# A change to a kernel

A Trainium2 kernel in raw Bass. Each change is traced through the code before it is run; then its result is given, and at the end why.

## The inputs

From the reference program:

~~~python
D_MODEL = 1024
BATCH = 1
SEQ = 1024
DEPTH = 1
N_MIXERS = 2
EPS = 1e-6
ATT_Q_HEADS = 16
ATT_KV_HEADS = 4
ATT_GROUP = ATT_Q_HEADS // ATT_KV_HEADS
ATT_HEAD_DIM = 64
WINDOW = 128
ATT_BLOCK = 128
REL_BUCKETS = 32
REL_MAX_DIST = 128
RET_HEADS = 4
RET_QK_DIM = D_MODEL // RET_HEADS
RET_V_DIM = 2 * RET_QK_DIM
RET_CHUNK = 128
ROPE_BASE = 10000.0
FFN_HIDDEN = -(-8 * D_MODEL // (3 * 256)) * 256
CHUNK = 64
N_MOD = 6
M_HEADS = 4
M_QK_DIM = 128
M_V_DIM = 256
M_QK_WIDTH = M_HEADS * M_QK_DIM
M_V_WIDTH = M_HEADS * M_V_DIM
CONV_WIDTH = 4
A_HEADS = 8
Q_LORA = 384
KV_LORA = 256
QK_NOPE = 128
QK_ROPE = 64
V_HEAD = 128
A_V_WIDTH = A_HEADS * V_HEAD
ROPE_THETA = 10000.0
Q_BLOCK = 128
N_BRANCHES = 2
IN_SIZES = (M_QK_WIDTH, M_QK_WIDTH, M_V_WIDTH, M_V_WIDTH, M_HEADS, M_HEADS,
            Q_LORA, KV_LORA, QK_ROPE, N_BRANCHES * D_MODEL)
D_IN = sum(IN_SIZES)
IN_SPLIT_POINTS = tuple(sum(IN_SIZES[:i + 1]) for i in range(len(IN_SIZES) - 1))
N_GROUPS = 4
def setup_inputs(seed=0):
    out = dict(first_inputs(seed))
    for name, value in second_inputs(seed + 1).items():
        if name != "x":
            out[name + "_2"] = value
    return out
def setup_inputs(seed=0):
    import zlib
    import numpy as np
    out = dict(_drawn_inputs(seed))
    spreads = {}
    factors = {'att_sink': 64.0,
     'mix_norm_pre': 3.931,
     'mix_norm_post': 2.864,
     'ffn_norm_pre': 2.675,
     'ffn_norm_post': 3.423,
     'mod_b_2': 3.458,
     'norm1_g_2': 8.0,
     'conv_b_2': 8.0,
     'igate_b_2': 64.0,
     'fgate_b_2': 7.545,
     'q_norm_g_2': 8.0,
     'kv_norm_g_2': 8.0,
     'w_uq_2': 3.751,
     'norm2_g_2': 5.39,
     'b_group_2': 7.762,
     'b_router_2': 8.0,
     'final_norm_g_2': 7.517}
    for name, (base, spread) in spreads.items():
        noise = np.random.default_rng([zlib.crc32(name.encode()), seed]).standard_normal(out[name].shape)
        drawn = base * np.exp(spread * noise) if base else spread * noise
        out[name] = __import__('jax').numpy.asarray(drawn.astype(out[name].dtype))
    for name, factor in factors.items():
        out[name] = (out[name] * factor).astype(out[name].dtype)
    return out
~~~

## The kernel

This version passes the check below. Parts that the changes do not touch are left out, as marked.

~~~python
from contextlib import ExitStack
import numpy as np
import concourse.bass as bass
from concourse import mybir
F32 = mybir.dt.float32
F32R = mybir.dt.float32r
I32 = mybir.dt.int32
U32 = mybir.dt.uint32
ACT = mybir.ActivationFunctionType
ALU = mybir.AluOpType
AX = mybir.AxisListType
P = 128
D = 1024
KD = D // P
# ... lines 15 to 19 left out
KF = FFN // P
KIB = 1024
BASE = 16512
X_AT = BASE
A_AT = X_AT + 32 * KIB
B_AT = A_AT + 64 * KIB
W_AT = B_AT + 64 * KIB
C_AT = W_AT + 24 * KIB
FREE_AT = C_AT + 4 * KIB
# ... lines 29 to 43 left out
    def place(self, name, shape, dt, at):
        return self.nc.alloc_sbuf_tensor_at(name, shape, dt, offset=at)
# ... lines 46 to 56 left out
        hi = self.place(name + "_w_hi", [P, 2, kw], F32R, at)
        lo = self.place(name + "_w_lo", [P, 2, kw], F32R, at + 8 * kw)
# ... lines 59 to 63 left out
class FirstWeights:
    def __init__(self, chip, name, w_dram, kw, hi, lo, raw=None):
        self.chip, self.w_dram, self.hi, self.lo = chip, w_dram, hi, lo
        self.raw = chip.place(name + "_first_raw", [P, kw], F32, FREE_AT + 5 * KIB)[:] if raw is None else raw
        self.arrived, self.hi_made = chip.sem(name + "_arrived"), chip.sem(name + "_first_hi")
    def end_sp(self, sp):
        sp.dma_start(self.raw, self.w_dram[0, :, :]).then_inc(self.arrived, 16)
# ... lines 71 to 73 left out
    def end_dve(self, dve):
# ... lines 75 to 79 left out
class NextProduct:
    EARLY = 6
    def __init__(self, chip, name, w_dram, w, halves, early=EARLY):
        self.early = early
        self.nc, self.w_dram, self.halves = chip.nc, w_dram, halves
        self.raw, self.hi, self.lo = (t[:, 0, :] for t in w)
        self.arrived, self.hi_made, self.lo_made = (chip.sem(f"{name}_next_{x}") for x in ("arrived", "hi_made", "lo_made"))
    def on_sp(self, sp):
        sp.dma_start(self.raw, self.w_dram[0, :, :]).then_inc(self.arrived, 16)
    def on_act(self, act):
# ... lines 90 to 96 left out
    def on_dve(self, dve):
        self.halves.subtract(dve, range(0, self.early))
class LaterModulation:
    TILES, SPLIT = 8, 5
    def __init__(self, chip, name, w_dram, cond_at, mod_at, places, cols=384, slots=1):
        self.chip, self.w_dram, self.cond_at, self.mod_at, self.COLS, self.slots = chip, w_dram, cond_at, mod_at, cols, slots
# ... lines 103 to 108 left out
        self.w_in = [chip.sem(f"{name}_w_in{u}") for u in range(slots)]
        self.summed, self.turned = (chip.sem(f"{name}_{x}") for x in ("summed", "turned"))
    def on_sp(self, sp, j, u):
        t = 2 * j + u
        sp.wait_ge(self.summed, KD * t + KD)
        if self.slots == 2:
            sp.dma_start(self.w[u][:].rearrange("p k n -> p (k n)"),
                         self.w_dram[ds(t), :, :].rearrange("s p n -> p (s n)")).then_inc(self.w_in[u], 16)
            return
        cut = self.SPLIT * self.COLS
        for w, part in zip(self.w, (slice(0, cut), slice(cut, KD * self.COLS))):
            sp.dma_start(w[:].rearrange("p k n -> p (k n)"),
                         self.w_dram[ds(t), :, part].rearrange("s p n -> p (s n)")).then_inc(self.w_in[0], 16)
    def start_sp(self, sp):
        sp.sem_inc(self.summed, KD * self.slots)
    def start_pe(self, pe):
        pe.sem_inc(self.turned, 2)
    def on_dve(self, dve, j, u):
        t = 2 * j + u
        made = KD * t + KD * self.slots
        acc = self.acc[u][:]
        if self.slots == 2:
            dve.wait_ge(self.w_in[u], 16 * j + 16)
        else:
            dve.wait_ge(self.w_in[0], 32 * t + 32)
        dve.wait_ge(self.turned, t + 1)
        for k in range(KD):
            if self.slots == 2:
                w = self.w[u][:, k, :]
            else:
                w = self.w[0][:, k, :] if k < self.SPLIT else self.w[1][:, k - self.SPLIT, :]
            c = self.chip.act_c[:, self.cond_at + k:self.cond_at + k + 1]
            if k == 0:
                dve.tensor_scalar(acc, w, c, None, ALU.mult).then_inc(self.summed, 1)
            else:
                dve.wait_ge(self.summed, made + k)
                dve.scalar_tensor_tensor(acc, w, c, acc, ALU.mult, ALU.add).then_inc(self.summed, 1)
    def turn(self, pe, t, slot):
        pe.wait_ge(self.summed, KD * t + KD + KD * self.slots)
# ... lines 148 to 152 left out
    def on_pe(self, pe, j, u):
# ... lines 154 to 160 left out
    def end_pe(self, pe):
        self.turn(pe, self.TILES - 1, 1)
    def end_dve(self, dve):
# ... lines 164 to 167 left out
def rstd_steps(chip, name, width, n, bank, summed, out):
# ... lines 169 to 171 left out
    def on_dve(dve):
        dve.wait_ge(root, 1)
        nc.vector.reciprocal(out[:], out[:]).then_inc(done, 1)
        dve.wait_ge(done, 1)
    def on_act(act):
# ... lines 177 to 179 left out
def norm_modulate(chip, name, xs, n_k, n, load_x=None, update=None, gain=None, scale_col=None, shift_col=None,
# ... lines 181 to 187 left out
    coef = chip.place(name + "_coef", [P, KD], F32, FREE_AT + 13 * KIB + 128)
# ... lines 189 to 205 left out
        engine.tensor_tensor(lo[:, k, :], full(k), hi[:, k, :].bitcast(F32), ALU.subtract).then_inc(q["lo"], 1)
# ... lines 207 to 210 left out
    with nc.Block() as block:
        @block.sync
        def _(sp):
            if beside:
                beside[0](sp)
            if load_x is not None:
                for u in range(4):
                    sp.dma_start(xs[:, 2 * u:2 * u + 2, :], load_x[:, 2 * u:2 * u + 2, :]).then_inc(x_in[u], 16)
# ... lines 219 to 276 left out
                    nc.vector.tensor_copy(coef[:, 0:n_k], gain).then_inc(q["coef"], 1)
# ... lines 278 to 280 left out
                    nc.vector.tensor_tensor(coef[:], chip.mod[:, y_gate[0]:y_gate[0] + KD], y_gate[1], ALU.mult).then_inc(q["coef"], 1)
# ... lines 282 to 321 left out
def gemm(chip, name, w_dram, n_m, n_k, hi, lo, n, banks_read, on_act=None, on_dve=None, on_pool=None,
         on_sp=None, on_pe=None, start=None, end=None, chunks=1, raw_at=None, halves=None, unroll=False, w=None, ahead=None,
         following=None, first_sp=None, second_sp=None):
    nc = chip.nc
    start, end = start or {}, end or {}
# ... lines 327 to 341 left out
    def pairs(engine, body, unroll=False):
# ... lines 343 to 352 left out
    with nc.Block() as block:
        @block.sync
        def _(sp):
# ... lines 356 to 361 left out
            def load(s, slot):
                sp.wait_ge(hi_made, s + 1)
                sp.wait_ge(lo_made, s + 1)
                sp.dma_start(w_raw[:, slot, :], w_dram[ds(s), :, :].rearrange("m p n -> p (m n)")).then_inc(w_in[slot], 16)
# ... lines 366 to 522 left out
def project(chip, name, w_dram, n_k, hi, lo, n, y, acc, post_gain, gate_col, chunks=1, raw_at=None, load_x=None, beside=None, halves=None,
            spill=None, other=None, w=None, unroll=False, first_sp=None, second_sp=None, following=None):
    nc = chip.nc
    sq = [chip.place(f"{name}_sq{u}", [P, n], F32, FREE_AT + (5 + 4 * u) * KIB) for u in range(2)]
    coef = chip.place(name + "_coef", [P, KD], F32, FREE_AT + 13 * KIB + 256)
    squared, added, copied, coef_made = (chip.sem(f"{name}_{x}") for x in ("squared", "added", "copied", "coef_made"))
    x_in = chip.sem(name + "_x_in")
    def start_sp(sp):
        sp.sem_inc(copied, 2)
        if beside:
            beside.start_sp(sp)
# ... lines 534 to 536 left out
    def end_dve(dve):
        dve.wait_ge(squared, KD + 1)
# ... lines 539 to 542 left out
    def end_pe(pe):
# ... lines 544 to 551 left out
    def on_pe(pe, j, u):
# ... lines 553 to 556 left out
    def end_sp(sp):
        if load_x is not None:
            sp.dma_start(chip.x[:], load_x).then_inc(x_in, 16)
            sp.wait_ge(x_in, 16)
    def start_act(act):
        if gate_col is not None:
            act.wait_ge(coef_made, 1)
    def on_act(act, j, u, sums, used, done):
        if following and 2 * j + u == KD - 1:
            act.wait_ge(used, done - 1)
            following.on_act(act)
        act.wait_ge(used, done)
        act.wait_ge(added, 2 * j + u + 1)
        nc.scalar.activation(sq[u][:], sums, ACT.Square).then_inc(squared, 1)
        if gate_col is None:
            nc.scalar.copy(tile_of(y, 2 * j + u), sums).then_inc(copied, 1)
        elif spill is None:
            nc.scalar.activation(tile_of(y, 2 * j + u), sums, ACT.Identity, scale=coef[:, ds(2 * j + u)]).then_inc(copied, 1)
        else:
            if j >= 1:
                act.wait_ge(y_sent[u], 16 * j)
            nc.scalar.activation(y_ring[u][:], sums, ACT.Identity, scale=coef[:, ds(2 * j + u)]).then_inc(copied, 1)
            act.wait_ge(copied, 2 * j + u + 3)
            act.dma_start(spill[2 * j + u, :, :], y_ring[u][:]).then_inc(y_sent[u], 16)
        if other:
            other.on_act(act, 2 * j + u)
    def start_dve(dve):
        if gate_col is not None:
            nc.vector.tensor_tensor(coef[:], chip.mod[:, gate_col:gate_col + KD], post_gain, ALU.mult).then_inc(coef_made, 1)
        nc.vector.memset(acc[:], 0.0).then_inc(added, 1)
        nc.vector.memset(sq[1][:], 0.0).then_inc(squared, 1)
    def on_dve(dve, j, u, sums, used, done):
        if beside:
            beside.on_dve(nc.vector, j, u)
        if following and 2 * j + u == KD - 1:
            following.on_dve(dve)
        dve.wait_ge(squared, 2 * j + u + 1)
        dve.wait_ge(added, 2 * j + u + 1)
        nc.vector.tensor_tensor(acc[:], acc[:], sq[1 - u][:], ALU.add).then_inc(added, 1)
        if other:
            other.on_dve(dve, 2 * j + u)
    gemm(chip, name, w_dram, KD, n_k, hi, lo, n, lambda pe, j, u: pe.wait_ge(copied, 2 * j + u + 1),
         on_act=on_act, on_dve=on_dve, on_sp=beside and beside.on_sp, on_pe=on_pe,
         start={"act": start_act, "dve": start_dve, "sp": start_sp, "pe": start_pe},
         end={"sp": end_sp, "dve": end_dve, "pe": end_pe, "act": end_act},
         chunks=chunks, raw_at=raw_at, halves=halves, unroll=unroll or other is not None, w=w, following=following, second_sp=second_sp, first_sp=first_sp)
class Sevenths:
    EARLY = 7
    G_AT = A_AT + 32 * KIB
    FIRST_ORDER = ("gate_a", "gate_b")
    ORDER = ("sum2", "sum1", "sum3", "sum4", "up_b")
    def __init__(self, chip, w_dram, w_out_dram, w_out, y, y_acc, x_dram, g_dram, m2_dram, s0_dram):
        self.chip, self.nc, self.w_dram, self.y, self.y_acc, self.x_dram = chip, chip.nc, w_dram, y, y_acc, x_dram
        self.g_dram, self.m2_dram, self.s0_dram = g_dram, m2_dram, s0_dram
        place = chip.place
# ... lines 612 to 636 left out
        self.coef = place("fi_coef", [P, 2, KD], F32, FREE_AT + 18 * KIB)
        self.sq = two("sq", B_AT + 60 * KIB)
        self.sq_sum = place("fi_sq_sum", [P, HALF], F32, B_AT + 58 * KIB)
        self.w_out = w_out
# ... lines 641 to 671 left out
    def on_sp(self, sp, early):
        q = self.q
        def load_first(j):
            sp.dma_start(self.first_raw[j % 2][:].rearrange("p a n -> p (a n)"), self.w_dram[2 * j, :, :]).then_inc(self.first_in[j % 2], 16)
        def load(j):
            sp.dma_start(self.raw[j % 2][:].rearrange("p m a n -> p m (a n)"),
                         self.w_dram[2 * j:2 * j + 2, :, :].rearrange("m p n -> p m n")).then_inc(self.raw_in[j % 2], 16)
# ... lines 679 to 709 left out
        for j in range(KF - 1):
# ... lines 711 to 719 left out
            if j == 4:
                early.load(sp, lambda: sp.wait_ge(q["out_lo"], 1), (0,))
        return store
    def on_pe(self, pe):
        q, chip, mm_ = self.q, self.chip, self.nc.tensor.matmul
# ... lines 725 to 743 left out
        for half in range(2):
            mm_(chip.psum[:, 1 + half, :], chip.ones[:], self.y_acc[:, half * HALF:(half + 1) * HALF], start=True, stop=True)\
                .then_inc(q["y_summed"], 1)
        for k in range(KD):
            pe.wait_ge(q["squared"], k + 1)
            mm_(chip.psum[:, 3, :], chip.ones[:], self.sq[k % 2][:], start=(k == 0), stop=(k == KD - 1)).then_inc(q["used"], 1)
# ... lines 750 to 782 left out
    def on_act(self, act, early):
        q, nc, chip = self.q, self.nc, self.chip
# ... lines 785 to 845 left out
        for half in range(2):
            act.wait_ge(q["y_summed"], half + 1)
# ... lines 848 to 851 left out
        for k in range(KD):
# ... lines 853 to 855 left out
            act.activation(self.sq[k % 2][:], self.x(k, 0), ACT.Square).then_inc(q["squared"], 1)
# ... lines 857 to 862 left out
        for n in range(2 * KF + 1):
# ... lines 864 to 873 left out
            if 2 <= n <= 9:
                k = n - 2
                act.wait_ge(q["x_new"], KD + k + 1)
                if k == 0:
                    act.activation(self.sq_sum[:], self.x(0, 1), ACT.Square).then_inc(q["squared"], 1)
                else:
                    if k >= 3:
                        act.wait_ge(q["added"], k - 2)
                    act.activation(self.sq[k % 2][:], self.x(k, 1), ACT.Square).then_inc(q["squared"], 1)
# ... lines 883 to 891 left out
        for j in range(KF):
# ... lines 893 to 905 left out
            if j == 2:
                act.wait_ge(q["out_in"], 16)
                nc.scalar.copy(self.w_out[1][:, 0, :], self.out_raw[:]).then_inc(q["out_hi"], 1)
    def on_dve(self, dve, early):
        q, v, chip = self.q, self.nc.vector, self.chip
# ... lines 911 to 924 left out
        def update(k, half):
            n = 2 * KD * half + k
            if k >= 2:
                dve.wait_ge(q["x_new"], KD * half + k - 1)
# ... lines 929 to 931 left out
            v.tensor_tensor(self.x(k, half), self.x(k, half), self.t[k % 2][:], ALU.add).then_inc(q["x_new"], 1)
        def scaled(k, half):
            if k >= 2:
                dve.wait_ge(q["full_made"], KD * half + k - 1)
            v.tensor_tensor(self.t[k % 2][:], self.x(k, half), self.rstd[:], ALU.mult).then_inc(q["t_made"], 1)
# ... lines 937 to 1003 left out
        for n in range(2 * KF):
# ... lines 1005 to 1012 left out
            elif n <= 10:
                if n <= 8:
                    update(n - 1, 1)
                if n >= 4:
                    k = n - 3
                    dve.wait_ge(q["squared"], KD + k + 1)
                    if k >= 2:
                        dve.wait_ge(q["added"], k - 1)
                    v.tensor_tensor(self.sq_sum[:], self.sq_sum[:], self.sq[k % 2][:], ALU.add).then_inc(q["added"], 1)
# ... lines 1022 to 1091 left out
    def run(self, early):
        q = self.q
        with self.nc.Block() as block:
            @block.sync
            def _(sp):
# ... lines 1097 to 1101 left out
                early.load(sp, lambda: sp.wait_ge(early.lo_made, self.EARLY), (4,))
# ... lines 1103 to 1112 left out
class LoadTiles:
    def __init__(self, tiles, free, until):
        self.tiles, self.free, self.until = tiles, free, until
    def on_act(self, act, m):
        if 1 <= m <= len(self.tiles.tiles):
            self.tiles.load(act, lambda: act.wait_ge(self.free, self.until), (m - 1,))
    def on_dve(self, dve, m):
        pass
    def on_pe(self, pe, m):
        pass
class UpdateAndNorm:
    def __init__(self, chip, acc, y_dram, gain, scale_col, shift_col, x_dram):
        self.chip, self.acc, self.y_dram, self.gain, self.scale_col, self.shift_col, self.x_dram = \
            chip, acc, y_dram, gain, scale_col, shift_col, x_dram
        self.rstd = chip.place("un_rstd", [P, HALF], F32, FREE_AT + 2 * KIB)
        self.coef = chip.place("un_coef", [P, KD], F32, FREE_AT + 4 * KIB)
# ... lines 1129 to 1131 left out
        self.y_summed, self.y_root, self.y_inverted, self.y_scaled, self.x_new, self.squared, self.added, self.summed, self.root, \
            self.inverted, self.t_made, self.x_sent, self.x_in = \
            (chip.sem("un_" + s) for s in ("y_summed", "y_root", "y_inverted", "y_scaled", "x_new", "squared", "added", "summed", "root",
# ... lines 1135 to 1138 left out
    def load_x(self, sp):
        sp.dma_start(self.chip.x[:], self.x_dram).then_inc(self.x_in, 16)
    def load_y(self, act, k):
        if k >= 2:
            act.wait_ge(self.y_scaled, k - 1)
        act.dma_start(self.ring[k % 2][:], self.y_dram[k, :, :]).then_inc(self.y_in[k % 2], 16)
    def on_act(self, act, m):
# ... lines 1146 to 1156 left out
        elif m <= 4:
# ... lines 1158 to 1160 left out
            for n in (2 * m - 6, 2 * m - 5):
                if n >= 1:
                    act.wait_ge(self.added, 2 * n - 1)
                for u in range(2):
                    act.activation(self.ring[u][:], self.x(2 * n + u), ACT.Square).then_inc(self.squared, 1)
# ... lines 1166 to 1168 left out
    def on_dve(self, dve, m):
# ... lines 1170 to 1184 left out
        elif m <= 4:
            for n in (2 * m - 6, 2 * m - 5):
                dve.wait_ge(self.squared, 2 * n + 2)
# ... lines 1188 to 1206 left out
    def on_pe(self, pe, m):
# ... lines 1208 to 1214 left out
class LastNorm:
# ... lines 1216 to 1220 left out
        self.chip, self.y, self.y_acc, self.gain, self.scale_col, self.shift_col = chip, y, y_acc, gain, scale_col, shift_col
        self.hi, self.lo, self.x_dram = hi, lo, x_dram
# ... lines 1223 to 1226 left out
        self.sq = [chip.place(f"ln_sq{u}", [P, HALF], F32, B_AT + (56 + 2 * u) * KIB) for u in range(4)]
        self.coef = chip.place("ln_coef", [P, KD], F32, FREE_AT + 12 * KIB)
# ... lines 1229 to 1232 left out
    def x(self, k, half=1):
# ... lines 1234 to 1236 left out
    def first_pair(self, pe, w_hi, w_lo, hi, lo, w_lo_made, used):
        chip, mm_ = self.chip, self.chip.nc.tensor.matmul
# ... lines 1239 to 1254 left out
        for k in range(KD):
            pe.wait_ge(self.squared, k + 1)
            mm_(chip.psum[:, 5, :], chip.ones[:], self.sq[k % 4][:], start=(k == 0), stop=(k == KD - 1)).then_inc(self.used, 1)
# ... lines 1258 to 1262 left out
    def on_act(self, act, split):
        chip = self.chip
# ... lines 1265 to 1274 left out
        for k in range(KD):
# ... lines 1276 to 1278 left out
            act.activation(self.sq[k % 4][:], self.x(k), ACT.Square).then_inc(self.squared, 1)
# ... lines 1280 to 1292 left out
    def on_dve(self, dve, split_first):
        chip, v = self.chip, self.chip.nc.vector
# ... lines 1295 to 1330 left out
def ffn(chip, w_in_dram, w_out_dram, mod_w_dram, att_y, att_acc, y_dram, x_dram, g_dram, m2_dram, s0_dram):
    w_out = chip.weights_in_turns("ffo", KF // 2 * P, A_AT + 16 * KIB)
    g = [chip.place(f"ff{h}_g", [P, KF, 2, HALF], F32R, A_AT + 32 * KIB) for h in range(2)]
    acc = [chip.place(f"ff{h}_yacc", [P, HALF], F32, FREE_AT + (14 + 2 * h) * KIB) for h in range(2)]
    y = chip.place("ff1_y", [P, KD, HALF], F32, A_AT)
    gate_up = Sevenths(chip, w_in_dram, w_out_dram, w_out, att_y, att_acc, x_dram, g_dram, m2_dram, s0_dram)
    first = TileHalves(chip, "ff0g", g_dram[0], gate_up.g_sent[0],
                       ((range(0, 3), A_AT + 56 * KIB), (range(3, 7), A_AT), (range(7, 11), A_AT + 8 * KIB), (range(11, 15), X_AT + 16 * KIB),
                        (range(15, 19), A_AT), (range(19, 21), X_AT + 24 * KIB), (range(21, 22), X_AT + 28 * KIB)),
                       g[0][:, :, 0, :], g[0][:, :, 1, :], first=Sevenths.EARLY, between=11)
    gate_up.run(first)
# ... lines 1342 to 1359 stand in the diff
BAND = 3 * P
BIG = -8.0e30
def token_major(chip, pe, a_hi, a_lo, w_hi, w_lo, n_k, width, before, summed, bank=0):
    nc = chip.nc
    for n in range(NB):
        before(n)
        for k in range(n_k):
            for p3, (a, w) in enumerate(((a_hi, w_hi), (a_hi, w_lo), (a_lo, w_hi))):
                mm = nc.tensor.matmul(chip.psum[:, bank + n % 2, 0:width], a[:, k, n * P:(n + 1) * P],
                                      w[:, k * width:(k + 1) * width], start=(k == 0 and p3 == 0),
                                      stop=(k == n_k - 1 and p3 == 2))
        mm.then_inc(summed, 1)
class BandWeights:
    KW = KD * P
    TILES = 3 * 4
    def __init__(self, chip, w_dram):
        self.nc, self.w_dram = chip.nc, w_dram
        self.raw = chip.place("ba_raw", [P, 2, self.KW], F32, B_AT + 24 * KIB)
        self.hi = [chip.place(f"ba_w_hi{u}", [P, self.KW], F32R, W_AT + 8 * u * KIB) for u in range(2)]
        self.lo = [chip.place(f"ba_w_lo{u}", [P, self.KW], F32R, W_AT + (16 + 4 * u) * KIB) for u in range(2)]
        self.w_in = [chip.sem(f"ba_w_in{u}") for u in range(2)]
        self.hi_made, self.lo_made = chip.sem("ba_hi_made"), chip.sem("ba_lo_made")
    def load(self, sp, s):
        if s >= 2:
            sp.wait_ge(self.lo_made, s - 1)
        sp.dma_start(self.raw[:, s % 2, :], self.w_dram[s, :, :]).then_inc(self.w_in[s % 2], 16)
# ... lines 1386 to 1392 left out
def opening(chip, A, h_hi, h_lo, v, bias, bias_table_dram, weights):
# ... lines 1394 to 1407 left out
    coef = chip.place("op_coef", [P, KD], F32, FREE_AT + 16 * KIB + 128)
# ... lines 1409 to 1421 left out
    def half(a, n):
# ... lines 1423 to 1425 left out
    with nc.Block() as block:
        @block.sync
        def _(sp):
            sp.dma_start(cond[:], A["conds"]).then_inc(q["cond_in"], 16)
# ... lines 1430 to 1432 left out
            sp.dma_start(v_raw[:], A["band_wv"]).then_inc(q["wv_in"], 16)
# ... lines 1434 to 1438 left out
            sp.dma_start(chip.mod_bias[:], A["mod_b"]).then_inc(q["small_in"], 16)
            sp.dma_start(chip.gains[:], A["gains"].rearrange("p (g k) -> p g k", k=KD)).then_inc(q["small_in"], 16)
            sp.dma_start(rel[:], A["rel"]).then_inc(q["tables_in"], 16)
            sp.dma_start(onehot[:], A["onehot"]).then_inc(q["tables_in"], 16)
            sp.dma_start(mask[:], A["outside"]).then_inc(q["tables_in"], 16)
# ... lines 1444 to 1595 left out
            v_.scalar_tensor_tensor(coef[:], chip.mod[:, SC:SC + KD], 1.0, chip.gains[:, 0, :], ALU.add, ALU.mult).then_inc(q["coef"], 1)
# ... lines 1597 to 1637 left out
        lo, hi = max(0, n - 1), min(NB, n + 2)
# ... lines 1639 to 1809 left out
class Halves:
    splits = False
    def __init__(self, chip, name, y, hi, lo, n_k, slot=0, first=0, between=None):
        self.between = between
        self.nc, self.y, self.hi, self.lo, self.n_k, self.slot, self.first = chip.nc, y, hi, lo, n_k, slot, first
# ... lines 1815 to 1823 left out
    def on_act(self, act, second=None):
# ... lines 1825 to 1830 left out
    def on_dve(self, dve):
        self.subtract(dve, range(self.first, self.n_k))
    def on_pe(self, pe, slot, k, part):
        if slot == self.slot and part < 2:
            pe.wait_ge((self.hi_made, self.lo_made)[part], k + 1)
class LateHalves(Halves):
# ... lines 1837 to 1839 left out
    def on_act(self, act, second=None):
# ... lines 1841 to 1844 left out
    def on_dve(self, dve):
        for step in self.steps:
            step(dve, XH - 1, 1)
        super().on_dve(dve)
class TileHalves(Halves):
    def __init__(self, chip, name, g_dram, sent, groups, hi, lo, first, between):
        super().__init__(chip, name, None, hi, lo, KF, first=first, between=between)
# ... lines 1852 to 1859 left out
    def load(self, engine, wait, groups):
        wait()
        for n in groups:
            tiles = self.tiles[n]
            for k in tiles[-2:]:
                engine.wait_ge(self.sent[k % 2], 16 * (k // 2) + 16)
            engine.dma_start(self.whole[n][:], self.g_dram[tiles[0]:tiles[-1] + 1, :, :].rearrange("k p t -> p k t")).then_inc(self.arrived[n], 16)
# ... lines 1867 to 1878 left out
def latents(chip, A, h_hi, h_lo, lat, ckv_hi, ckv_lo, key_hi, key_lo, table, sums, weights, halves, kept):
# ... lines 1880 to 1882 left out
    sq = {0: chip.place("lat_sq0", [P, S], F32, B_AT + 8 * KIB), 1: chip.place("lat_sq1", [P, S], F32, B_AT + 12 * KIB),
# ... lines 1884 to 1890 left out
    def start_act(act):
        act.sem_inc(q["copied"], 2)
        act.dma_start(table[:], A["rope"]).then_inc(q["loaded"], 16)
        act.dma_start(fold[:], A["fold"]).then_inc(q["loaded"], 16)
# ... lines 1895 to 1898 left out
    def on_act(act, j, u, sums, used, done):
        m = 2 * j + u
        act.wait_ge(used, done)
        if m in sq:
            nc.scalar.activation(sq[m][:], sums, ACT.Square).then_inc(q["squared"], 1)
# ... lines 1904 to 1914 left out
    def on_dve(dve, j, u, sums, used, done):
        v, m = nc.vector, 2 * j + u
        if m == 1:
            dve.wait_ge(q["squared"], 2)
            v.tensor_tensor(sq[0][:], sq[0][:], sq[1][:], ALU.add).then_inc(q["paired"], 1)
        elif m == KEY:
            dve.wait_ge(q["loaded"], 32)
            dve.wait_ge(q["copied"], KEY + 3)
            v.tensor_tensor(turned[:], lat[:, at[KEY], :], table[:], ALU.mult).then_inc(q["made"], 1)
        elif m == GATES:
            weights.split_v_lo(dve)
        elif m == CQ:
            dve.wait_ge(q["root"], 1)
            v.reciprocal(rstd[:], rstd[:]).then_inc(q["rstd"], 1)
            dve.wait_ge(q["rstd"], 1)
            for k in range(KV_K):
                v.tensor_tensor(lat[:, at[k], :], lat[:, at[k], :], rstd[:], ALU.mult).then_inc(q["t"], 1)
            for k in range(KV_K):
                dve.wait_ge(q["t"], k + 1)
                v.tensor_scalar(lat[:, at[k], :], lat[:, at[k], :], chip.gains[:, 6, Q_K + k:Q_K + k + 1], None, ALU.mult)\
                    .then_inc(q["full"], 1)
        elif m == CQ + 1:
            dve.wait_ge(q["folded"], 1)
            key = chip.psum[:, 6:8, :].rearrange("p h t -> p (h t)")
            v.memset(key_lo[0:64, :].bitcast(F32), 0.0)
            v.tensor_copy(key_hi[:], key).then_inc(q["key_made"], 1)
            dve.wait_ge(q["key_made"], 1)
            v.tensor_tensor(key_lo[64:P, :], key[64:P, :], key_hi[64:P, :].bitcast(F32), ALU.subtract)
            dve.wait_ge(q["squared"], 4)
            v.tensor_tensor(sq[CQ][:], sq[CQ][:], sq[CQ + 1][:], ALU.add)
            for k in range(KV_K):
                dve.wait_ge(q["hi"], k + 1)
                v.tensor_tensor(ckv_lo[:, k, :], lat[:, at[k], :], ckv_hi[:, k, :].bitcast(F32), ALU.subtract)
    def on_pe(pe, j, u):
# ... lines 1949 to 1959 left out
    gemm(chip, "lat", A["w_lat"], N_LAT, KD, h_hi, h_lo, S, lambda pe, j, u: pe.wait_ge(q["copied"], 2 * j + u + 1),
         on_act=on_act, on_dve=on_dve, on_pe=on_pe, start={"act": start_act},
         raw_at=raw_at, halves=halves, unroll=True)
class KeptRemainder:
# ... lines 1964 to 1967 left out
    def load(self, sp, first, end):
        sp.dma_start(self.tile[:, first:end, :].bitcast(F32), self.dram[:, first:end, :]).then_inc(self.back, 16)
class LatentWeights:
    WQ, WK, WN = 0, Q_K * P, (Q_K + KV_K) * P
    def __init__(self, chip, w_dram, wv_dram):
        self.nc, self.w_dram, self.wv_dram = chip.nc, w_dram, wv_dram
        self.raw = chip.place("la_raw", [P, self.WN], F32, W_AT + 12 * KIB)
        self.hi = chip.place("la_w_hi", [P, self.WN], F32R, W_AT + 4 * KIB)
        self.lo = chip.place("la_w_lo", [P, self.WN], F32R, W_AT + 8 * KIB)
# ... lines 1977 to 1993 left out
    def load(self, sp, h):
        sp.dma_start(self.raw[:], self.w_dram[ds(h), :, :].rearrange("h p n -> p (h n)")).then_inc(self.w_in, 16)
class TurnedQueries:
# ... lines 1997 to 1999 left out
        self.chip, self.w_dram, self.table_dram, self.kept = chip, w_dram, table_dram, kept
        width = 4 * Q_K * P
        self.raw = chip.place("tq_raw", [P, width], F32, A_AT + 14 * KIB)
        self.hi = chip.place("tq_w_hi", [P, width], F32R, A_AT + 20 * KIB)
        self.lo = chip.place("tq_w_lo", [P, width], F32R, A_AT + 26 * KIB)
# ... lines 2005 to 2017 left out
    def start_sp(self, sp):
        sp.wait_ge(self.kept.sent, 16)
        sp.dma_start(self.raw[:], self.w_dram).then_inc(self.w_in, 16)
# ... lines 2021 to 2029 left out
    def load(self, sp, h, out, arrived):
        for part in range(self.PARTS):
            sp.dma_start(out[part * 32:(part + 1) * 32, :].bitcast(F32), self.dram[part, ds(32 * h, 32), :]).then_inc(arrived, 16)
# ... lines 2033 to 2369 left out
class GateRows:
    ONE, LI, F, T, B, G, M = range(7)
    def __init__(self, chip, gates, bias_dram, rows_dram, g_cols, first):
        self.chip, self.gates, self.bias_dram, self.rows_dram, self.g_cols = chip, gates, bias_dram, rows_dram, g_cols
        self.first = first
# ... lines 2375 to 2379 left out
    def start_sp(self, sp):
        sp.dma_start(self.bias[:], self.bias_dram).then_inc(self.loaded, 16)
    def start_dve(self, dve):
        dve.memset(self.r[:, self.ONE, :], 1.0).then_inc(self.step, 1)
    def on_act(self, act, j, u):
# ... lines 2385 to 2407 left out
    def on_dve(self, dve, j, u):
        v, r, step = self.chip.nc.vector, self.r, self.step
        ONE, LI, F, T, B, G, M = self.ONE, self.LI, self.F, self.T, self.B, self.G, self.M
        if (j, u) == (2, 1):
            dve.wait_ge(step, 5)
            v.tensor_scalar(r[:, T, :], r[:, T, :], 1.0, None, ALU.add).then_inc(step, 1)
        elif (j, u) == (4, 1):
            dve.wait_ge(step, 7)
            v.tensor_scalar(r[:, F, :], r[:, F, :], 0.0, None, ALU.min).then_inc(step, 1)
            dve.wait_ge(step, 8)
            v.tensor_tensor(r[:, F, :], r[:, F, :], r[:, G, :], ALU.subtract).then_inc(step, 1)
            dve.wait_ge(step, 9)
            v.tensor_tensor_scan(r[:, B, :], r[:, ONE, :], r[:, F, :], 0.0, ALU.mult, ALU.add).then_inc(step, 1)
        elif (j, u) == (5, 1):
            dve.wait_ge(step, 10)
            v.tensor_tensor(r[:, G, :], r[:, LI, :], r[:, B, :], ALU.subtract).then_inc(step, 1)
            dve.wait_ge(step, 11)
            v.tensor_tensor_scan(r[:, M, :], r[:, ONE, :], r[:, G, :], 0.0, ALU.mult, ALU.max).then_inc(step, 1)
            dve.wait_ge(step, 12)
            v.tensor_tensor(r[:, T, :], r[:, B, :], r[:, M, :], ALU.add).then_inc(step, 1)
        elif (j, u) == (7, 0):
            self.first.on_dve(dve)
# ... lines 2430 to 2432 left out
    def end_pe(self, pe):
# ... lines 2434 to 2436 left out
    def end_dve(self, dve):
        dve.wait_ge(self.g_turned, 1)
        self.chip.nc.vector.tensor_copy(self.g_cols[:].rearrange("p h n -> p (h n)"), self.chip.psum[:, 7, 0:XH * NB])
class FirstHeadWeights:
    def __init__(self, chip, w_dram):
        self.nc, self.w_dram = chip.nc, w_dram
        self.raw = chip.place("ml_raw", [P, 2, KD * P], F32, X_AT + 4 * KIB)
        self.hi = chip.place("ml_hi", [P, 2, KD * P], F32R, X_AT + 12 * KIB)
        self.lo = chip.place("ml_lo", [P, 2, KD * P], F32R, X_AT + 20 * KIB)
        self.arrived = [chip.sem(f"ml_first_in{m}") for m in range(2)]
        self.hi_made = chip.sem("ml_first_hi")
    def on_sp(self, sp):
        for m in range(2):
            sp.dma_start(self.raw[:, m, :], self.w_dram[m, :, :]).then_inc(self.arrived[m], 16)
    def on_act(self, act):
# ... lines 2452 to 2454 left out
    def on_dve(self, dve):
        for m in range(2):
            dve.wait_ge(self.hi_made, m + 1)
            self.nc.vector.tensor_tensor(self.lo[:, m, :], self.raw[:, m, :], self.hi[:, m, :].bitcast(F32), ALU.subtract)
def mlstm(chip, first, part_stored, w_dram, wv_dram, conv_dram, rows_dram, g_cols, h_hi, h_lo, y, sums_dram, ahead):
# ... lines 2460 to 2478 left out
    later = chip.place("ml_later", [P, P], F32, FREE_AT + 17 * KIB)
# ... lines 2480 to 2492 left out
    def span(c, j):
        first = max(c * HALF, j * P)
# ... lines 2495 to 2531 left out
    with nc.Block() as block:
# ... lines 2533 to 2564 left out
        def _(pool):
            nc.gpsimd.memset(zero[:], 0.0).then_inc(s_["zero_made"], 1)
            nc.gpsimd.memset(later[:], 0.0).then_inc(s_["later_made"], 1)
# ... lines 2568 to 2734 left out
def merge(chip, name, w_dram, h, branch, out, part_dram, last, halves, beside=None, w=None, following=None):
# ... lines 2736 to 2740 left out
    def on_act(act, j, u, sums, used, done):
# ... lines 2742 to 2756 left out
    def on_dve(dve, j, u, sums, used, done):
        if u == 0 and following and isinstance(j, int) and j == KD - 1:
            following.on_dve(dve)
        if u == 1:
            dve.wait_ge(used, done)
            dve.wait_ge(th_made, j + 2)
            if last:
                dve.wait_ge(added, j + 1)
            else:
                dve.wait_ge(stored, 16 * j + 16)
            nc.vector.scalar_tensor_tensor(mix[:, 0, :], th[:], 1.0, sums, ALU.add, ALU.mult).then_inc(mixed, 1)
            if last:
                dve.wait_ge(mixed, j + 2)
                dve.wait_ge(part_in, 16 * j + 16)
                nc.vector.tensor_tensor(tile_of(out, j), mix[:, 0, :], part[:], ALU.add).then_inc(added, 1)
        if beside:
            beside.on_dve(dve, j, u)
    def end_dve(dve):
        if beside:
            beside.end_dve(dve)
    def end_pe(pe):
        if beside:
            beside.end_pe(nc.tensor)
# ... lines 2780 to 2782 left out
    def start_sp(sp):
        sp.sem_inc(mixed, 1)
        sp.sem_inc(th_made, 1)
        if last:
            sp.sem_inc(added, 1)
        if beside:
            beside.start_sp(sp)
        if not last:
            sp.sem_inc(stored, 16)
    def end_sp(sp):
        if beside:
            beside.end_sp(sp)
    gemm(chip, name, w_dram, 2 * KD, KD, (h[0], branch[0]), (h[1], branch[1]), S,
         lambda pe, j, u: pe.wait_ge((th_made, mixed)[u], j + 1), on_act=on_act, on_dve=on_dve,
# ... lines 2797 to 2805 stand in the diff
    x_in = [chip.sem(f"go_x_in{u}") for u in range(2)]
    def start_sp(sp):
# ... lines 2808 to 2818 stand in the diff
        act.wait_ge(added, 2 * j + u + 3)
        act.wait_ge(summed, 2 * j + u + 1)
        nc.scalar.activation(sq[u][:], tile_of(chip.x, 2 * j + u), ACT.Square).then_inc(squared, 1)
    def start_dve(dve):
        nc.vector.memset(acc[:], 0.0).then_inc(halved, 1)
        nc.vector.memset(sq[1][:], 0.0).then_inc(squared, 1)
# ... lines 2825 to 2830 stand in the diff
                                       ALU.mult, ALU.add).then_inc(added, 1)
        dve.wait_ge(squared, 2 * j + u + 1)
# ... lines 2833 to 2839 stand in the diff
N_MORE = (TOPK * S - NE) // P
N_BLK = NE + N_MORE
N_OUT = G + NE
FAR = 1000.0
def norm_route(chip, gain, scale_col, shift_col, wr_dram, br_dram, h, h_tm_dram, x_tm, slot_w, more_rows, token_ids,
               xg, raw, squares, gate_col, gate_r, weights, in_blk, of_blk, go_on):
    nc = chip.nc
    x = chip.x
    tt = [chip.place(f"n3_t{u}", [P, HALF], F32, B_AT + (56 + 2 * u) * KIB) for u in range(4)]
    rstd = chip.place("n3_rstd", [P, S], F32, W_AT + 12 * KIB)
    wr = chip.place("ro_wr", [P, KD, N_OUT], F32, W_AT)
    br = chip.place("ro_br", [N_OUT, 1], F32, W_AT + 2 * KIB)
    coef = chip.place("n3_coef", [P, KD], F32, W_AT + 2 * KIB + 64)
# ... lines 2853 to 2890 left out
    def half(a, n):
        return a[:, n * HALF:(n + 1) * HALF]
    with nc.Block() as block:
# ... lines 2894 to 2989 left out
        def _(act):
# ... lines 2991 to 3016 left out
            for n in range(2):
                act.wait_ge(q["product"], n + 1)
                nc.scalar.activation(half(lgt, n), chip.psum[0:N_OUT, 2 + n, :], ACT.Identity, bias=br[:, 0:1]).then_inc(q["lgt"], 1)
# ... lines 3020 to 3026 left out
        def _(dve):
# ... lines 3028 to 3033 left out
            v.scalar_tensor_tensor(coef[:], chip.mod[:, scale_col:scale_col + KD], 1.0, gain, ALU.add, ALU.mult).then_inc(q["coef"], 1)
# ... lines 3035 to 3037 left out
            for n in range(2):
                dve.wait_ge(q["root"], n + 1)
                v.reciprocal(half(rstd, n), half(rstd, n)).then_inc(q["rstd"], 1)
                dve.wait_ge(q["rstd"], n + 1)
                for k in range(KD):
                    if KD * n + k >= 4:
                        dve.wait_ge(q["whole"], KD * n + k - 3)
                    v.tensor_tensor(tt[k % 4][:], half(x[:, k, :], n), half(rstd, n), ALU.mult).then_inc(q["t"], 1)
# ... lines 3046 to 3078 left out
            v.tensor_tensor(o32[:, 3, :, :], csum[:].rearrange("p e t -> p t e"), m, ALU.subtract).then_inc(q["before"], 1)
# ... lines 3080 to 3178 left out
def experts_programs(chip, raw, xg, h_tm_dram, sums_dram, more_rows, token_ids, slot_w, weights, in_blk, of_blk, combine):
# ... lines 3180 to 3215 left out
    def on_sp(sp, route):
        sp.wait_ge(route["ids"], 2)
        combine.start_sp(sp)
        for i in range(3, N_BLK + 1):
            if i < N_BLK and order[i] < NE:
                g_free(sp, i)
                raw.load_g(sp, i, order[i])
            if i >= 4 and order[i - 1] < NE:
                d_free(sp, i - 1)
                raw.load_d(sp, i - 1, order[i - 1])
        combine.on_sp(sp)
# ... lines 3227 to 3258 left out
    def on_pe(pe, route):
# ... lines 3260 to 3317 left out
    def on_act(act):
# ... lines 3319 to 3373 left out
    def on_dve(dve, t_stored):
# ... lines 3375 to 3428 left out
class Combine:
# ... lines 3430 to 3434 left out
        self.chip, self.x_tm, self.gate_r, self.sums_dram, self.final_dram, self.out_dram = \
# ... lines 3436 to 3446 left out
        self.sq = chip.place("co_sq", [P, D], F32, W_AT)
# ... lines 3448 to 3463 left out
    def start_sp(self, sp):
        sp.dma_start(self.fin_r[:], self.final_dram.broadcast_to([P, D])).then_inc(self.fin_in, 16)
    def on_sp(self, sp):
        sp.wait_ge(self.ready, 1)
        for i in (4, 0, 1, 5, 2, 6, 3, 7):
            sp.dma_start(self.tile(i), self.sums_dram[i * P:(i + 1) * P, :]).then_inc(self.e_in[i], 16)
        for n, i in enumerate(self.ORDER):
            sp.wait_ge(self.made, n + 1)
            sp.dma_start(self.out_dram[i * P:(i + 1) * P, :], self.y[:, i, :]).then_inc(self.out_done, 16)
        sp.wait_ge(self.out_done, 16 * NB)
# ... lines 3474 to 3497 left out
    def on_pe(self, pe):
# ... lines 3499 to 3524 left out
    def on_act(self, act):
# ... lines 3526 to 3528 left out
        for n, i in enumerate(self.ORDER):
# ... lines 3530 to 3532 left out
            nc.scalar.activation(self.sq[:], self.pair(i), ACT.Square, accum_out=st[:, 0, i:i + 1]).then_inc(self.summed, 1)
# ... lines 3534 to 3542 left out
    def on_dve(self, dve, psum_o):
        v, st = self.chip.nc.vector, self.st
        def scale(i):
            dve.wait_ge(self.e_in[i], 16)
            v.tensor_tensor(self.tile(i), self.tile(i), self.gate_r[:], ALU.mult)\
                .then_inc(self.to_add if i in self.ADDED else self.scaled, 1)
        def finish(i):
            n = self.ORDER.index(i)
            dve.wait_ge(self.root, n + 1)
            v.reciprocal(st[:, 3, i:i + 1], st[:, 2, i:i + 1]).then_inc(self.var, 1)
            dve.wait_ge(self.var, n + 1)
            v.scalar_tensor_tensor(self.y[:, i, :], self.pair(i), st[:, 3, i:i + 1], self.fin_r[:],
                                   ALU.mult, ALU.mult).then_inc(self.made, 1)
        v.tensor_tensor(self.o[:], psum_o, self.gate_r[:], ALU.mult).then_inc(self.o_made, 1)
        dve.wait_ge(self.o_hi_made, 1)
        v.tensor_tensor(self.o_lo[:], self.o[:], self.o_hi[:].bitcast(F32), ALU.subtract).then_inc(self.o_lo_made, 1)
        scale(4)
        scale(0)
        scale(1)
        scale(5)
        scale(2)
        dve.wait_ge(self.fin_in, 16)
        finish(0)
        finish(1)
        scale(6)
        finish(2)
        scale(3)
        scale(7)
        finish(4)
        finish(5)
        finish(3)
        finish(6)
        finish(7)
def two_blocks(nc, A):
    with ExitStack() as ctx:
        chip = Chip(nc, ctx)
        low = 32 * KIB
        bias_rows = nc.dram_tensor("bias_rows", [AH, HALF], F32).ap()
        x_mid = nc.dram_tensor("x_mid", [P, KD, S], F32).ap()
        part = nc.dram_tensor("merged_part", [KD, P, S], F32).ap()
        decay_rows = nc.dram_tensor("decay_rows", [3, XH, S], F32).ap()
        h_tm = nc.dram_tensor("h_token_major", [S, D], F32).ap()
        sums = nc.dram_tensor("expert_sums", [S, D], F32).ap()
# ... lines 3586 to 3618 left out
        last = LastNorm(chip, *ff_last, chip.gains[:, 4, :], 56, 48, h[0], h[1], x_mid)
        kept = KeptRemainder(chip, h[1])
        queries = TurnedQueries(chip, A["w_lar"], A["rope_heads"], kept)
        latents(chip, A, h[0], h[1], lat, ckv[0], ckv[1], key[0], key[1], table, cq_sums, la_w, last, kept)
# ... lines 3623 to 3625 left out
        latent_attention(chip, la_w, queries, lat[:, 4:N_LAT, :], cq_sums, cq, ckv, key, branch,
                         FirstWeights(chip, "ga", A["w_merge_a"], KD * P, ga_w[1], ga_w[2], raw=ga_raw[:]))
# ... lines 3628 to 3630 left out
        ml_first = FirstHeadWeights(chip, A["w_ml"])
        part_stored = merge(chip, "ga", A["w_merge_a"], h, branch_s, None, part, last=False,
                            halves=Halves(chip, "la_s", branch, branch_s[0], branch_s[1], KD, slot=1, between=4), w=ga_w,
                            beside=GateRows(chip, lat[:, 0, :], A["gate_bias"], decay_rows, g_cols, ml_first))
        gm_w = chip.weights("gm", KD * P)
        ahead = FirstWeights(chip, "gm", A["w_merge_m"], KD * P, gm_w[1], gm_w[2], raw=gm_w[0][:, 0, :])
        steps, y_made = mlstm(chip, ml_first, part_stored, A["w_ml"], A["w_mlv"], A["conv"], decay_rows, g_cols, h[0], h[1], branch, sums, ahead)
        merged = chip.place("merged", [P, KD, S], F32, X_AT)
        merged_s = pair("merged_s", A_AT)
        go_w = chip.weights("go", KD * P)
        me_s = Halves(chip, "me_s", merged, merged_s[0], merged_s[1], KD, first=NextProduct.EARLY)
# ... lines 3642 to 3648 stand in the diff
        more_rows = chip.place("more_rows", [P, N_MORE], I32, C_AT + 2304)
        slot_w = chip.place("slot_weights", [P, N_BLK], F32, C_AT + 2304 + 64)
        token_ids = chip.place("token_ids", [P, N_BLK], I32, C_AT + 2304 + 256)
        weights = chip.place("route_weights", [P, TOPK, NB], F32, C_AT + 2304 + 448)
        in_blk = chip.place("in_blk", [P, TOPK * NB, P], F32, FREE_AT)
        of_blk = chip.place("of_blk", [P, TOPK * NB, N_BLK], F32, W_AT + 8 * KIB)
        gate_r = chip.place("gate_row", [P, D], F32, A_AT + 60 * KIB)
        raw = ExpertWeights(chip, A["w_experts_gu"], A["w_experts_d"])
        xg = [chip.place(f"ex_xg{u}", [P, D], F32, at)
              for u, at in enumerate((W_AT + 16 * KIB, W_AT + 20 * KIB, A_AT + 56 * KIB))]
        norm_route(chip, chip.gains[:, 5, :], 80, 72, A["w_route"], A["b_route"], whole, h_tm, x_tm, slot_w, more_rows,
                   token_ids, xg, raw, squares, 88, gate_r, weights, in_blk, of_blk,
                   experts_programs(chip, raw, xg, h_tm, sums, more_rows, token_ids, slot_w, weights, in_blk, of_blk,
                                    Combine(chip, x_tm, gate_r, token_ids, sums, A["final_gain"], A["out"])))
# ... lines 3663 to 3731 left out
        "w_out": feature_tiles(I["w_out_2"][0]),
# ... lines 3733 to 3751 left out
~~~

## The check

Each version is built for the chip and then run in the instruction-level simulator with its race detector on. The run must end, and the outputs must be finite and agree with the reference within bounds. A version can fail by a data race, a semaphore race, a deadlock, NaN or inf, wrong values, a read of memory that it has not written, or a refusal by the build. The simulator fills memory that was never written with NaN and refuses most reads of bytes that still belong to an earlier tile.

## Change 1, to the kernel above

~~~diff
--- before.py
+++ after.py
@@ -1342,18 +1342,16 @@
     second = TileHalves(chip, "ff1g", g_dram[1], gate_up.g_sent[1],
                         ((range(0, 6), X_AT), (range(6, 11), X_AT + 12 * KIB), (range(11, 16), X_AT + 22 * KIB), (range(16, 22), A_AT)),
                         g[1][:, :, 0, :], g[1][:, :, 1, :], first=SECOND_EARLY, between=SECOND_EARLY + 3)
-    def later(half):
-        return LaterModulation(chip, f"ff{half}m", mod_w_dram[8 * half:8 * half + 8, :, :], KD, (6 + 3 * half) * KD,
-                               (B_AT + 56 * KIB, A_AT + 27 * KIB))
+    later = LaterModulation(chip, "ff0m", mod_w_dram[0:8, :, :], KD, 6 * KD, (B_AT + 56 * KIB, A_AT + 27 * KIB))
     project(chip, "ff0o", w_out_dram, KF, g[0][:, :, 0, :], g[0][:, :, 1, :], HALF, None, acc[0], chip.gains[:, 3, :], 40, chunks=2,
-            beside=later(0), spill=y_dram, halves=first, w=w_out, unroll=True, first_sp=lambda sp: first.load(sp, lambda: None, (6,)),
+            beside=later, spill=y_dram, halves=first, w=w_out, unroll=True, first_sp=lambda sp: first.load(sp, lambda: None, (6,)),
             other=LoadTiles(second, first.lo_made, KF), following=NextProduct(chip, "ff1o", w_out_dram, w_out, second, SECOND_EARLY))
     update = UpdateAndNorm(chip, acc[0], y_dram, chip.gains[:, 4, :], 56, 48, x_dram)
     def load_x(sp):
         sp.wait_ge(second.lo_made, KF)
         update.load_x(sp)
     project(chip, "ff1o", w_out_dram, KF, g[1][:, :, 0, :], g[1][:, :, 1, :], HALF, y, acc[1], chip.gains[:, 3, :], 40, chunks=2,
-            beside=later(1), other=update, halves=second, w=w_out, unroll=True, second_sp=load_x)
+            other=update, halves=second, w=w_out, unroll=True, second_sp=load_x)
     return y, acc[1]
 AH, AG, DH = 16, 4, 64
 HPG = AH // AG
@@ -2797,9 +2795,9 @@
          start={"dve": start_dve, "sp": start_sp}, end={"sp": end_sp, "dve": end_dve, "pe": end_pe},
          halves=halves, unroll=beside is not None, w=w, following=following)
     return stored
-def gated_output(chip, w_dram, hi, lo, gate_col, load_x, halves, w):
+def gated_output(chip, w_dram, hi, lo, gate_col, load_x, halves, w, beside):
     nc = chip.nc
-    coef = chip.place("go_coef", [P, KD], F32, FREE_AT)
+    coef = chip.place("go_coef", [P, KD], F32, FREE_AT + 3 * KIB + 512)
     acc = chip.place("go_acc", [P, S], F32, FREE_AT + 4 * KIB)
     sq = [chip.place(f"go_sq{u}", [P, S], F32, FREE_AT + (8 + 4 * u) * KIB) for u in range(2)]
     halved, added, squared, summed = (chip.sem("go_" + x) for x in ("halved", "added", "squared", "summed"))
@@ -2808,11 +2806,13 @@
         sp.sem_inc(added, 2)
         for u in range(2):
             sp.sem_inc(x_in[u], 16)
+        beside.start_sp(sp)
     def on_sp(sp, j, u):
         m = 2 * j + u
         sp.wait_ge(halves.lo_made, m + 1)
         sp.wait_ge(x_in[u], 16 * j + 16)
         sp.dma_start(tile_of(chip.x, m), load_x[:, ds(m), :].rearrange("p m t -> p (m t)")).then_inc(x_in[u], 16)
+        beside.on_sp(sp, j, u)
     def start_act(act):
         act.sem_inc(summed, 1)
     def on_act(act, j, u, sums, used, done):
@@ -2825,6 +2825,7 @@
         nc.vector.tensor_scalar(coef[:], chip.mod[:, gate_col:gate_col + KD], 0.5, None, ALU.mult).then_inc(halved, 1)
         dve.wait_ge(halved, 2)
     def on_dve(dve, j, u, sums, used, done):
+        beside.on_dve(nc.vector, j, u)
         dve.wait_ge(used, done)
         dve.wait_ge(x_in[u], 16 * j + 32)
         nc.vector.scalar_tensor_tensor(tile_of(chip.x, 2 * j + u), sums, coef[:, ds(2 * j + u)], tile_of(chip.x, 2 * j + u),
@@ -2833,7 +2834,8 @@
         dve.wait_ge(summed, 2 * j + u + 1)
         nc.vector.tensor_tensor(acc[:], acc[:], sq[1 - u][:], ALU.add).then_inc(summed, 1)
     gemm(chip, "go", w_dram, KD, KD, hi, lo, S, lambda pe, j, u: pe.wait_ge(added, 2 * j + u + 1),
-         on_act=on_act, on_dve=on_dve, on_sp=on_sp, start={"act": start_act, "dve": start_dve, "sp": start_sp}, halves=halves, w=w)
+         on_act=on_act, on_dve=on_dve, on_sp=on_sp, start={"act": start_act, "dve": start_dve, "sp": start_sp, "pe": beside.start_pe},
+         end={"dve": beside.end_dve, "pe": beside.end_pe}, on_pe=beside.on_pe, halves=halves, w=w)
     return acc, sq[1]
 G, EPG, TOPK, DE = 4, 8, 2, 256
 NE = G * EPG
@@ -3642,7 +3644,8 @@
         merge(chip, "gm", A["w_merge_m"], h, branch_s, merged, part, last=True,
               halves=LateHalves(chip, "ml_s", branch, branch_s[0], branch_s[1], KD, steps, y_made, slot=1), w=gm_w,
               following=NextProduct(chip, "go", A["w_out"], go_w, me_s))
-        squares = gated_output(chip, A["w_out"], merged_s[0], merged_s[1], 64, x_mid, halves=me_s, w=go_w)
+        squares = gated_output(chip, A["w_out"], merged_s[0], merged_s[1], 64, x_mid, halves=me_s, w=go_w,
+                               beside=LaterModulation(chip, "gom", A["mod_w2"][8:16, :, :], KD, 9 * KD, (B_AT, B_AT + 12 * KIB), slots=2))
         chip.renew_semaphores()
         whole = chip.place("h3", [P, KD, S], F32, B_AT)
         x_tm = chip.place("x_tm", [P, NB, D], F32, A_AT)
~~~

### Trace

1. Hunks in order.
   - `ffn`: the factory `later(half)` becomes one `LaterModulation` "ff0m" (tiles 0 to 7, mod columns from 48). The "ff1o" project loses `beside`.
   - `gated_output` signature: gains `beside`. `go_coef` moves from FREE_AT to FREE_AT + 3584.
   - SP: `beside.start_sp` is added after the `x_in` increments, and `beside.on_sp` after each x load.
   - DVE: `beside.on_dve` is added before the wait on `used`.
   - gemm call: adds start "pe", ends "dve" and "pe", and `on_pe`.
   - `two_blocks`: "gom" on `A["mod_w2"][8:16]`, mod_at 72, places B_AT and B_AT + 12 KiB, `slots=2`.

2. Who reads the moved columns, and when? TILES = 8 tiles of 384 columns give 24 groups of 128. "ff0m" therefore makes mod columns 48..71, and "gom" makes 72..95. Readers before the new product: `UpdateAndNorm(..., 56, 48, ...)` reads 48..63, `LastNorm(..., 56, 48, ...)` the same, and `gated_output(..., 64, ...)` reads 64..71. All belong to "ff0m". Columns 80, 72 and 88 are read by `norm_route`, which follows `gated_output`. No printed reader of 72..95 comes too early.

3. The removed `beside` in "ff1o". `start_sp` has `if beside:`, `on_dve` has `if beside:`, and the gemm argument is `beside and beside.on_sp`, which gives None. The bodies of `end_dve`, `end_pe`, `on_pe` and the PE start are left out, but the parameter defaults to None. The waits that went away are on the "ff1m" semaphores, which belonged to that object; `UpdateAndNorm` waits on its own `un_` names and on its sends and loads. `unroll=True` and `other=update` are unchanged. No remaining printed wait depended on "ff1m".

4. Space of the two weight slots. One tile is 8 x 384 x 4 = 12288 bytes = 12 KiB, so the slots take B_AT..+12 KiB and +12..+24 KiB, without overlap. Does anything else live there during "go"? `merged` and `chip.x` are at X_AT, `merged_s` fills A from A_AT, and `go_w` is the W region. `acc` and `sq` are FREE_AT + 4..16 KiB. `h3` is placed at B_AT only after `gated_output`. The `h` and branch operands are last used by `merge` "gm", an earlier call with its own `nc.Block()`. Nothing printed in "go" reads B.

5. FREE region. `go_coef` is [P, 8] F32, 32 bytes, at 3584..3616, below `go_acc` at 4096. Two accumulators of 384 x 4 = 1536 bytes would be 3072 bytes; if they start at FREE_AT they end at 3072, below 3584. The placement lines 103 to 108 are left out, so where they really stand cannot be confirmed. The old `go_coef` at FREE_AT would meet an accumulator there, which fits the move. `coef` is written by DVE in `start_dve` and read only as `coef[:, ds(2 * j + u)]`, with the wait `halved, 2` kept.

6. Counts of `summed` with `slots=2`. `start_sp` adds 8 x 2 = 16.
   - SP t=0 waits 8, t=1 waits 16; both are met at once. t=2 waits 24 = 16 + 8, so tile 0 has been consumed before w[0] is overwritten. t=7 waits 64 = 16 + 48, so tiles 0..5 are done and slot 1 is free.
   - DVE t=0: made = 16; k=0 takes it to 17; k=1 waits 17; k=7 waits 23 and makes 24. t=7: made = 72, ending at 80.
   - PE `turn(7)` waits 56 + 8 + 16 = 80, met exactly.

7. `w_in[u]`. Tile t = 2j + u waits 16j + 16: t=0 gives 16 on slot 0, t=2 gives 32, t=6 gives 64; slot 1 does the same for t=1, 3, 5, 7. Could two DMAs share one semaphore in flight? The Trainium skill (DMA: Bandwidth & Descriptors) warns that this lets partial counts satisfy a wait. The load of t=2 is issued only after `summed` 24, which follows the DVE wait on 16. One DMA per semaphore is in flight.

8. `turned`. `start_pe` adds 2, and DVE tile t waits t + 1. t=0 and t=1 pass at once. t=2 waits 3, so tile 0 must have been turned before acc[0] is rewritten. The final turn is done by `end_pe`. Lines 148 to 160 are left out, so the body of the turn and its treatment of t=0 under a register `j` are not visible. "go" passes no `unroll`, so `j` can be a register; the printed uses, `ds(t)`, `16 * j + 16` and `KD * t + KD`, are all linear, as gated_output's existing `16 * j + 32` is.

9. Ordering of initial increments. Could SP's 16 on `summed` race with DVE's first increment? The DVE first waits on `w_in[0]` at 16, which comes from a DMA issued by SP after `start_sp` and after its own wait on `summed`. The increment is therefore ordered ahead.

10. Possible cycle between SP and DVE. SP at m: wait `halves.lo_made` m + 1, wait `x_in`, issue x, then wait `summed` 8m + 8, and issue the modulation tile. DVE at m: modulation tile m, then `used`, then `x_in`.
    - At m=0 SP needs `lo_made` 1; parts 0..5 are made by `following` in "gm", since `me_s` has `first=NextProduct.EARLY` = 6.
    - At m=6 SP needs `lo_made` 7. Parts 6 and 7 are needed by the first product already, and DVE(0) waits on its `used`, so they cannot stand behind DVE(0).
    - At m=3 SP waits `summed` 32, meaning tiles 0 and 1 are summed, while DVE may be at tile 2, whose load was issued one trip earlier.
    - Weight loads: `load` waits on the weight splits. `project` uses the same gemm hooks, with `beside.on_dve` first in its `on_dve` and `beside.on_sp` as its `on_sp`. The only added waits in front are the x ones above.
    No cycle closes.

11. PE against DVE. `turn(t-1)` needs DVE tile t-1, whose modulation work stands before its `used` wait and needs turning only up to t-3. PE can advance: the bank wait `added` 2j + u + 1 starts from 2, so product m needs the update of m-2. No cycle.

12. PSUM. "go" is S = 1024 columns wide, 2 banks of 512 fp32 per tile. The modulation's bank is in left-out lines. `latents` and `GateRows` use banks 6 and 7 beside S-wide gemms, so gemm leaves room there, but the bank of `turn` is unseen and remains a risk.

13. Operands and sources. DVE takes w and acc from SBUF with a [P, 1] scalar from `chip.act_c[:, KD + k]`. `act_c` must still hold the second condition after attention and mLSTM, and so must any bias used at the end. Both hang off `chip`; the printed C-region tiles placed later start at C_AT + 2304, and only after `gated_output`. No printed line overwrites them, though their placement is left out.

14. Results. `beside.end_dve` and `beside.end_pe` are both passed, so the last tile is turned and the mod columns are finished inside the "go" block. `chip.renew_semaphores()` and `norm_route` follow. `start_dve` reads mod 64..71 at the start, distinct from 72..95.

15. Weighing. Counts, slot reuse, SP/DVE order and consumers all close. The riskiest new access is the DMA into B_AT, closed against reuse by `sp.wait_ge(self.summed, KD * t + KD)` and against earlier tenants by the end of the "gm" block. What stays open is unseen: accumulator placement, the turn bank, and `act_c`. The forecast is a pass.

Verdict before the run: it passes the check (chance of passing: 80 in 100).

### Result

The version failed with a semaphore race.

~~~text
SemaphoreRace: Activation (I-11382) increments semaphore 201:ff1o_squared from 1 to 2 and is not ordered after DVE (I-11591)'s wait for it >= 1, which can be met by DVE (I-11589) (incremented it to 1) and also by this update: on hardware the wait may pass after either.
~~~

## Trying a fix

In project "ff1o", DVE (I-11589) is the memset of `sq[1]` in `start_dve`, which takes `squared` to 1; DVE (I-11591) belongs to the wait for 1 in `on_dve` at product 0. Activation (I-11382) is the first Square. It waits for `added` 1, which the memset of `acc` gives before the memset of `sq[1]`, so `squared` may reach 1 by the Square while `sq[1]` is unfinished. Removing `beside` from "ff1o" set this off: `beside.on_dve` stood before that wait, and its own waits on `summed` likely proved the memset complete. A repair can order the Square after the memset. Clearing `sq[1]` first, waiting for it, and only then giving `added` does so in every `project`. `gated_output` already has `dve.wait_ge(halved, 2)` behind its memset.

~~~diff
--- before.py
+++ after.py
@@ -584,6 +584,7 @@
         if gate_col is not None:
             nc.vector.tensor_tensor(coef[:], chip.mod[:, gate_col:gate_col + KD], post_gain, ALU.mult).then_inc(coef_made, 1)
+        nc.vector.memset(sq[1][:], 0.0).then_inc(squared, 1)
+        dve.wait_ge(squared, 1)
         nc.vector.memset(acc[:], 0.0).then_inc(added, 1)
-        nc.vector.memset(sq[1][:], 0.0).then_inc(squared, 1)
     def on_dve(dve, j, u, sums, used, done):
         if beside:
~~~

The first Square needs `added` 1, which now follows the DVE's wait for `squared` 1, so its increment is ordered after both the memset and that wait. The later wait for 1 is met beforehand. Totals stay 1 each at the start, no space changes, and the new wait depends only on the DVE, so it cannot deadlock. The remaining risk is a fault hidden in "go": the left-out placements, the bank of `turn`, or its register loop. Chance of passing: 84 in 100.

The patched version passed the check.

The run confirms that ordering the first Square behind the memset of `sq[1]` removes the race; the patched version was not run on a chip. The patch cures the fault. The swap and the new wait were not tested apart, so neither is proven necessary. The patch keeps all of the change. The order in which `gemm` runs its own DVE work, `start_dve` and `on_dve` stands in left-out lines.

## Why change 1 failed

An increment that a wait did not count is safe when it is ordered after the wait, or after the increments that the wait counted. This rule comes from the way waits for at least a count are judged. Before the change, `beside.on_dve` waited from k = 1 for later increments of its own queue. The Trainium skill (PSUM) calls that queue strict FIFO. That these waits kept the earlier version free of the report is inferred; no run tested it apart. Whether the Square could overtake the memset on a chip is not settled.

The trace in hindsight. Step 3 went wrong. It said that the removed waits were "on the "ff1m" semaphores, which belonged to that object" and concluded "No remaining printed wait depended on "ff1m"". It assumed that waits on private semaphores protect only their owner. They also stood between `start_dve`'s memsets and `dve.wait_ge(squared, 2 * j + u + 1)` on the same queue. Step 15 carried the error on: its list of what stays open names nothing in "ff1o".

The printed `project` gave enough to suspect this. `squared` has two incrementers, and with `beside` None no printed DVE wait in `start_dve` or at the head of `on_dve` confirms the first increment. Step 9 did put the question of an initial increment against another engine's first one, but only to `summed` in "gom", not to the block that lost its helper.

The counts in steps 6 to 8 recompute correctly. They concern "gom", which the message does not touch, and the patched version keeps "gom" unchanged.

To carry over. When a helper is removed from an engine's stream, look at the waits that now follow the start-up instructions directly. For each increment that such a wait does not count, check that it is ordered after the wait, or after the increments that the wait counts. A semaphore incremented by two engines is the place to start.
